# A change to a kernel

A Trainium2 kernel in Tile for eight cores. Each change is traced through the code before it is run; then its result is given, and at the end why.

## The inputs

From the reference program:

~~~python
D_MODEL = 1024
BATCH = 1
SEQ = 1024
DEPTH = 2
N_CONV_LAYERS = DEPTH // 2
N_ATTN_LAYERS = DEPTH - N_CONV_LAYERS
N_HEADS = 8
HEAD_DIM = D_MODEL // (2 * N_HEADS)
V_HEAD_DIM = 2 * HEAD_DIM
CONV_WIDTH = 31
FFN_CONV_WIDTH = 3
D_FF = ((8 * D_MODEL // 3 + 255) // 256) * 256
N_BUCKETS = 32
MAX_DISTANCE = 128
MAX_EXACT = N_BUCKETS // 2
Q_BLOCK = 128
EPS = 1e-6
kernel_name = "yoco_conformer_diffattn_hybrid"
_drawn_inputs = setup_float32
def setup_float32(seed: int = 0) -> dict:
    key = jax.random.key(0)
    ks = jax.random.split(key, 25)
    f32 = jnp.float32
    def nrm(k, shape, s):
        return jax.random.normal(k, shape, f32) * s
    D, F, H, A, Bn = D_MODEL, D_FF, N_HEADS, N_CONV_LAYERS, N_ATTN_LAYERS
    return {
        "x": nrm(ks[0], (BATCH, SEQ, D), 1.0),
        "c": nrm(ks[1], (BATCH, D), 1.0),
        "mod_w": nrm(ks[2], (DEPTH, D, 6 * D), D ** -0.5),
        "mod_b": nrm(ks[3], (DEPTH, 6 * D), 0.02),
        "norm_g": 1.0 + nrm(ks[4], (DEPTH, 4, D), 0.05),
        "cm_w1": nrm(ks[5], (A, D, 2 * D), D ** -0.5),
        "cm_b1": nrm(ks[6], (A, 2 * D), 0.02),
        "cm_dw": nrm(ks[7], (A, CONV_WIDTH, D), CONV_WIDTH ** -0.5),
        "cm_dwb": nrm(ks[8], (A, D), 0.02),
        "cm_ln_g": 1.0 + nrm(ks[9], (A, D), 0.05),
        "cm_ln_b": nrm(ks[10], (A, D), 0.02),
        "cm_w2": nrm(ks[11], (A, D, D), D ** -0.5),
        "cm_b2": nrm(ks[12], (A, D), 0.02),
        "kv_norm_g": 1.0 + nrm(ks[13], (D,), 0.05),
        "w_k": nrm(ks[14], (D, H * 2 * HEAD_DIM), D ** -0.5),
        "w_v": nrm(ks[15], (D, H * V_HEAD_DIM), D ** -0.5),
        "w_q": nrm(ks[16], (Bn, D, H * 2 * HEAD_DIM), D ** -0.5),
        "lam": nrm(ks[17], (Bn, 4, HEAD_DIM), 0.1),
        "subln_g": 1.0 + nrm(ks[18], (Bn, V_HEAD_DIM), 0.05),
        "w_o": nrm(ks[19], (Bn, H * V_HEAD_DIM, D), (H * V_HEAD_DIM) ** -0.5),
        "rel_bias": nrm(ks[20], (N_BUCKETS, H), 0.5),
        "ffn_w_in": nrm(ks[21], (DEPTH, D, 2 * F), D ** -0.5),
        "ffn_dw": nrm(ks[22], (DEPTH, FFN_CONV_WIDTH, 2 * F), FFN_CONV_WIDTH ** -0.5),
        "ffn_dwb": nrm(ks[23], (DEPTH, 2 * F), 0.02),
        "ffn_w_out": nrm(ks[24], (DEPTH, F, D), F ** -0.5),
    }
def setup_float32(seed=0):
    import zlib
    import numpy as np
    out = dict(_drawn_inputs(seed))
    spreads = {}
    factors = {'cm_b1': 4.677, 'cm_ln_b': 3.483, 'lam': 3.822, 'ffn_dwb': 3.51}
    for name, (base, spread) in spreads.items():
        noise = np.random.default_rng([zlib.crc32(name.encode()), seed]).standard_normal(out[name].shape)
        drawn = base * np.exp(spread * noise) if base else spread * noise
        out[name] = __import__('jax').numpy.asarray(drawn.astype(out[name].dtype))
    for name, factor in factors.items():
        out[name] = (out[name] * factor).astype(out[name].dtype)
    return out
def setup_inputs():
    return {k: jnp.asarray(v).astype(jnp.bfloat16) for k, v in setup_float32(0).items()}
~~~

## The kernel

This version passes the check below. Parts that the changes do not touch are left out, as marked.

~~~python
import math
import numpy as np
import concourse.bass as bass
from concourse import mybir
from concourse.libnrt import PhysicalAddress
from concourse.replica_groups import get_dma_mask_from_physical, logical_to_physical_core_id
BF = mybir.dt.bfloat16
I32 = mybir.dt.int32
F32 = mybir.dt.float32
ACTF = mybir.ActivationFunctionType
ALU = mybir.AluOpType
AX = mybir.AxisListType
D = 1024
S = 1024
KT = 8
P = 128
F = 2816
NJ = 22
EPS = 1e-6
GROUPS = [list(range(8))]
ALL = ("core_a", "core_b", "hbm")
def input_shard_spec():
    return {
        "x": (None, ALL, None),
        "c": (None, ALL),
        "mod_w": (None, ALL, None),
        "cm_dw": (None, None, ALL),
        "cm_dwb": (None, ALL),
        "w_k": (None, ALL),
        "w_v": (None, ALL),
        "w_q": (None, None, ALL),
        "rel_bias": (None, ALL),
    }
def _bucket(n):
    if n < 16:
        return n
    large = 16 + int(
        np.float32(np.log(np.float32(n) / np.float32(16)))
        / np.float32(math.log(128 / 16))
        * np.float32(16)
    )
    return min(large, 31)
def _bias_onehot():
    oh = np.zeros((32, 384), np.float32)
    mask = np.zeros((1, 384), np.float32)
    for m in range(384):
        n = 255 - m
        if n < 0:
            mask[0, m] = -1e30
        else:
            oh[_bucket(n), m] += 1.0
            oh[31, m] -= 1.0
    return oh, mask
def kernel(tc, ins, outs):
# ... lines 55 to 62 left out
    tscr = nc.dram_tensor("bias_scratch", [1, 384], BF)
    lam_init = 0.8 - 0.6 * math.exp(-0.3)
    pid = nc.partition_id()
    V = nc.vector
    A = nc.scalar
    G = nc.gpsimd
    PE = nc.tensor
    def act(out, in_, func, **kw):
        return A.activation(out, in_, func, **kw)
    with tc.sbuf_pool(name="const", bufs=1) as cp, tc.sbuf_pool(name="wts", bufs=1) as wp, tc.sbuf_pool(
        name="work", bufs=1
    ) as sp:
        conv_guard = tc.sbuf_pool(name="convp", bufs=1)
        cvp = conv_guard.__enter__()
        x_rows = sp.tile([P, D], BF, name="x_rows")
        nc.sync.dma_start(out=x_rows[:], in_=ins["x"][0, :, :])
        ident = cp.tile([P, P], BF, name="ident")
        A.dma_start(out=ident[:], in_=ident_d[:, :])
        c_col = cp.tile([P, 1], BF, name="c_col")
        A.dma_start(out=c_col[:], in_=ins["c"][0:1, :].rearrange("o p -> p o"))
        mw_et = wp.tile([P, 2048], BF, name="mw_e", tag="ffnw", bufs=12)
        mw_e = mw_et[:]
        nc.sync.dma_start(out=mw_e, in_=ins["mod_w"][0, :, 0:2048])
        vA = cp.tile([P, P], BF, name="vA")
        vB = cp.tile([P, P], BF, name="vB")
        vM = cp.tile([96, P], BF, name="vM")
        dwx = cp.tile([32, 4, 32], BF, name="dwx")
        V.memset(dwx[:, 0, :], 0.0)
        def rows(ap, n):
            return ap.rearrange("(r p) -> r p", p=P)
# ... lines 93 to 96 left out
        G.dma_start(out=vA[66:67, :], in_=ins["cm_dwb"][0:1, :])
# ... lines 98 to 101 left out
        w1x = wp.tile([P, 2, KT, 256], BF, name="w1x", tag="ffnw", bufs=12)
        w1, w1s = w1x[:, 0], w1x[:, 1]
        for h in range(2):
            nc.sync.dma_start(
                out=w1[:, :, h * P : (h + 1) * P],
                in_=ins["cm_w1"][0, :, bass.ds(pid * P + h * D, P)].rearrange("(k p) c -> p k c", p=P),
            )
        nc.sync.dma_start(
            out=vA[64:66, :], in_=ins["cm_b1"][0, :].rearrange("(h c) -> h c", h=2)[:, bass.ds(pid * P, P)]
        )
        ones = cp.tile([P, P], BF, name="ones")
        V.memset(ones[:], 1.0)
        onesf = cp.tile([1, P], F32, name="onesf")
        V.memset(onesf[:], 1.0)
        nhalf = cp.tile([P, 8], F32, name="nhalf")
        V.memset(nhalf[:], -0.5)
        identf = cp.tile([P, P], F32, name="identf")
        V.tensor_copy(identf[:], ident[:])
        def behind(ins, first):
            tc.add_manual_dep(
                ins.ins,
                first.ins.name,
                mybir.DependencyInfo(mybir.DependencyClass.NoSync, mybir.DependencyReason.DATA),
                reason="bank opener",
            )
        scr = cp.tile([8, 8], BF, name="gate_scr")
        def gate(src):
            gate.n += 1
            return nc.sync.dma_start(out=scr[gate.n : gate.n + 1, 0:2], in_=src)
        gate.n = -1
        def load(g, out, in_):
            d = nc.sync.dma_start(out=out, in_=in_)
            behind(d, g)
            return d
        win = [[None] * 11, [None] * 11]
        wout = [[None] * 6, [None] * 6]
        def ffn_load(gate, l, lo, hi, part=(0, 1)):
            last = gate
            for c in range(lo, hi):
                if c < 11:
                    t = win[l][c]
                    if t is None:
                        t = wp.tile([P, KT, 512], BF, name=f"win{l}_{c}", tag="ffnw", bufs=12)
# ... lines 145 to 151 left out
                else:
                    c -= 11
                    n = 4 if c < 5 else 2
                    t = wp.tile([P, 4, D], BF, name=f"wout{l}_{c}", tag="ffnw", bufs=12)
                    for kk in range(0, n, 2):
# ... lines 157 to 161 left out
                        )
                    wout[l][c] = t
            return last
        def bcast_collective(out, inp, pat, kind):
            with tc.collective(replica_groups=GROUPS, shared_outs=[out], sems=1) as cc:
                (recv,) = cc.sems
                inc = cc.remote_dma_broadcast_einops(out, inp, remote_sem=recv, **{kind: pat})
                cc.wait_inc(recv, inc, acquire=[out])
        grep = cp.tile([P, D], F32, name="grep")
        def gather(parts):
            with tc.collective(replica_groups=GROUPS, shared_outs=[p[0] for p in parts], sems=len(parts)) as cc:
                incs = [
                    cc.remote_dma_broadcast_einops(o, i, remote_sem=r, **{(k or ["repeat"])[0]: pat})
                    for (o, i, pat, *k), r in zip(parts, cc.sems)
                ]
                for p, n, r in zip(parts, incs, cc.sems):
                    cc.wait_inc(r, n, acquire=[p[0]])
        def rstd_col(ss, n, name):
            w = ss.shape[1]
            r = sp.tile([P, w], F32, name=f"r_{name}", tag="rc", bufs=4)
            V.tensor_scalar(r[:], ss, 1.0 / n, EPS, ALU.mult, ALU.add)
            return powhalf(r, w, name)
        def powhalf(r, w, name):
            y = sp.tile([P, w], F32, name=f"y_{name}", tag="ryc", bufs=4)
            powhalf.last = G.tensor_tensor(y[:], r[:], nhalf[:, 0:w], ALU.pow)
            return y
        def spread(dst, col):
            return PE.matmul(dst, col.broadcast_to([P, P]), identf[:], start=True, stop=True)
        def bc(ap2, n):
            return ap2.unsqueeze(1).broadcast_to([P, n, P])
        uT = cvp.tile([P, 31 + S], BF, name="uT")
        V.memset(uT[:, 0:31], 0.0)
        x4 = cvp.tile([P, 4, 1052], BF, name="x4")
        t4 = cvp.tile([P, 32, 32], BF, name="t4")
        with tc.psum_pool(name="psA", bufs=1) as pp:
            ssq = sp.tile([P, 1], F32, name="ssq")
            junk = sp.tile([P, D], BF, name="junk", tag="big", bufs=2)
            V.scalar_tensor_tensor(junk[:], x_rows[:], 1.0, x_rows[:], ALU.mult, ALU.mult, accum_out=ssq[:])
            xms0 = sp.tile([P, 1], F32, name="xms0")
            V.tensor_scalar(xms0[:], ssq[:], 1.0 / D, EPS, ALU.mult, ALU.add)
            rs0 = powhalf(xms0, 1, "x0")
            xn = sp.tile([P, D], BF, name="xn_rows", tag="big", bufs=2)
            xnT = sp.tile([P, KT, P], BF, name="xnT0", tag="xnT", bufs=2)
            for h in range(2):
                V.tensor_scalar(xn[:, h * 512 : (h + 1) * 512], x_rows[:, h * 512 : (h + 1) * 512], rs0[:, 0:1], None, ALU.mult)
                pt = pp.tile([P, 4, P], F32, name="pt", tag="a", bufs=4)
# ... lines 208 to 211 left out
            cact = cp.tile([P, 1], BF, name="cact")
            act(cact[:], c_col[:], ACTF.Silu)
            pm = pp.tile([P, 512], F32, name="pm_e", tag="b", bufs=2)
            for t in range(16):
                PE.matmul(pm[:, t : t + 1], mw_e[:, t * P : (t + 1) * P], cact[:], start=True, stop=True)
            mpe = cp.tile([P, 16], F32, name="mpe")
            V.tensor_copy(mpe[:], pm[:, 0:16])
            mge = cp.tile([P, 8, 16], F32, name="mge")
            xg = [sp.tile([P, 8, 2, P], BF, name=f"xg0_{h}", tag=f"xg{h}", bufs=1) for h in range(4)]
            gather(
                [(mge[:], mpe[:], "R p f -> S p R f")]
                + [(xg[h][:], xnT[:, 2 * h : 2 * h + 2, :], "R p k f -> S p R k f") for h in range(4)]
            )
            pv = pp.tile([P, 512], F32, name="pv", tag="b", bufs=2)
# ... lines 226 to 228 left out
            cA = cp.tile([P, 195], F32, name="cA")
            behind(V.tensor_copy(cA[:], pv[:, 0:195]), lastc)
            ng = lambda l, i: cA[:, (l * 4 + i) * 8 : (l * 4 + i) * 8 + 8]
            dwbc = cA[:, 66:67]
            mb = cA[:, 67:163]
            dcl = cA[:, 163:195]
            M = cp.tile([P, 96], F32, name="M")
            V.tensor_reduce(M[:, 0:16], mge[:].rearrange("p r t -> p t r"), AX.X, ALU.add)
            V.tensor_tensor(M[:, 0:16], M[:, 0:16], mb[:, 0:16], ALU.add)
            mv = lambda l, s: M[:, l * 48 + s * 8 : l * 48 + s * 8 + 8]
            Am0 = cp.tile([P, 8], F32, name="Am0")
            V.scalar_tensor_tensor(Am0[:], mv(0, 1), 1.0, ng(0, 0), ALU.add, ALU.mult)
            shb0 = cp.tile([P, 8], BF, name="shb0")
# ... lines 242 to 247 left out
            pb = pp.tile([P, 512], F32, name="pb", tag="b", bufs=2)
# ... lines 249 to 251 left out
            bab = cp.tile([P, 2], F32, name="bab")
            V.tensor_tensor(bab[:], pb[:, 0:2], cA[:, 64:66], ALU.add)
            hbg = cp.tile([P, 1], F32, name="hbg")
            hb = V.tensor_scalar(hbg[:], bab[:, 1:2], 0.5, None, ALU.mult)
            msk = cp.tile([P, 32], F32, name="msk")
# ... lines 257 to 265 left out
            wm = pp.tile([P, 512], F32, name="warm0", tag="a", bufs=4)
# ... lines 267 to 269 left out
            for h in range(4):
                for s in range(2):
                    for m in (1, 0):
                        if h == 0:
                            pu[s, m] = pp.tile([P, 512], F32, name=f"pu{s}{m}", tag="a", bufs=4)
                        for k in range(2):
                            kk = h * 2 + k
                            PE.matmul(
                                pu[s, m][:],
                                w1s[:, kk, m * P : (m + 1) * P],
                                xg[h][:, s * 4 : s * 4 + 4, k, :],
                                start=(kk == 0),
                                stop=(kk == 7),
                            )
            g1 = gate(xg[0][0:1, 0, 0, 0:2])
            lnb_rows = [("cm_ln_g", 0), ("cm_ln_b", 8)]
            mwr = wp.tile([P, 4096], BF, name="mwr", tag="ffnw", bufs=12)
# ... lines 287 to 292 left out
            anti = cp.tile([P, P], BF, name="anti")
            load(g1, anti[:], anti_d[:, :])
            oh = cp.tile([32, 384], BF, name="oh")
            load(g1, oh[:], oh_d[:, :])
            mrow = cp.tile([1, 384], F32, name="mrow")
            load(g1, mrow[:], mask_d[:, :])
            relc = cp.tile([32, 1], BF, name="relc")
            load(g1, relc[:], ins["rel_bias"][:, :])
            lamr = cp.tile([1, 256], BF, name="lamr")
            load(g1, lamr[:], ins["lam"][0:1, :, :].rearrange("o a b -> o (a b)"))
            b2row = cp.tile([1, D], BF, name="b2row")
            load(g1, b2row[:], ins["cm_b2"][0:1, :])
            vF = cp.tile([88, 4, P], BF, name="vF")
            load(g1, vF[:, 0:3, :], ins["ffn_dw"][:, :, :].rearrange("l t (j p) -> (l t j) p", p=P).rearrange("(i r) p -> r i p", r=88))
            load(g1, vF[:, 3, :], ins["ffn_dwb"][:, :].rearrange("l (j p) -> (l j) p", p=P))
            w2 = wp.tile([P, KT, D], BF, name="w2", tag="wo")
            def w2_load(g, k):
                load(g, w2[:, k : k + 2, :], ins["cm_w2"][0, k * P : (k + 2) * P, :].rearrange("(k p) c -> p k c", p=P))
# ... lines 311 to 313 left out
            cu = cvp.tile([P, S], BF, name="cu")
            for s in range(2):
                th = cvp.tile([P, 512], BF, name="th", tag="th", bufs=2)
                act(th[:], pu[s, 1][:], ACTF.Tanh, bias=hbg[:], scale=0.5)
                av = cvp.tile([P, 512], BF, name="av", tag="av", bufs=2)
                V.tensor_scalar(av[:], pu[s, 0][:], bab[:, 0:1], None, ALU.add)
                V.scalar_tensor_tensor(uT[:, 31 + s * 512 : 31 + (s + 1) * 512], th[:], 1.0, av[:], ALU.add, ALU.mult)
                lo, hi = (0, 540) if s == 0 else (540, 1052)
                for g in range(4):
                    for i in range(4):
                        dst = x4[i * 32 : (i + 1) * 32, g, lo:hi]
                        src = uT[g * 32 : (g + 1) * 32, lo + i : hi + i]
                        e = (g * 4 + i) % 16
                        if e in (3, 7, 11, 15):
                            act(dst, src, ACTF.Copy)
                        elif e in (1, 9):
                            G.tensor_copy(dst, src)
                        else:
                            V.tensor_copy(dst, src)
            pm2 = pp.tile([P, 512], F32, name="pm_r", tag="b", bufs=2)
            for t in range(32):
                PE.matmul(pm2[:, t : t + 1], mwr[:, t * P : (t + 1) * P], cact[:], start=True, stop=True)
            mpr = cp.tile([P, 32], F32, name="mpr")
            V.tensor_copy(mpr[:], pm2[:, 0:32])
            mgr = cp.tile([P, 8, 32], F32, name="mgr")
            for s in range(2):
                pcs = pp.tile([P, 512], F32, name=f"pc{s}", tag="b", bufs=2)
# ... lines 341 to 351 left out
            cg = sp.tile([P, KT, P], BF, name="cg", tag="xg0", bufs=1)
# ... lines 353 to 358 left out
            pf = pp.tile([P, 512], F32, name="pf", tag="b", bufs=2)
# ... lines 360 to 362 left out
            cF = cp.tile([P, 377], F32, name="cF")
            V.tensor_copy(cF[:], pf[:, 0:377])
            pbias = pp.tile([1, 384], F32, name="pbias", tag="b", bufs=2)
            PE.matmul(pbias[:], relc[:], oh[:], start=True, stop=True)
            trow = cp.tile([1, 384], BF, name="trow")
            V.tensor_tensor(trow[:], pbias[:], mrow[:], ALU.add)
            brev = cp.tile([P, 256], BF, name="brev")
            lp = cp.tile([1, 2, 64], F32, name="lp")
            lv = lamr[:].rearrange("o (a b c) -> o a b c", a=2, b=2)
            V.tensor_tensor(lp[:], lv[:, :, 0, :], lv[:, :, 1, :], ALU.mult)
            ls = cp.tile([1, 2], F32, name="ls")
            V.tensor_reduce(ls[:], lp[:], AX.X, ALU.add)
            lng, lnb, kvg, subg = (cF[:, 352:360], cF[:, 360:368], cF[:, 368:376], cF[:, 376:377])
            sqc = sp.tile([P, KT, P], BF, name="sqc", tag="big", bufs=2)
# ... lines 377 to 380 left out
            pst = pp.tile([P, 2], F32, name="pst", tag="b", bufs=2)
# ... lines 382 to 385 left out
            mo = cvp.tile([P, 2], F32, name="mo")
            V.tensor_scalar(mo[:, 0:1], pst[:, 0:1], 1.0 / D, None, ALU.mult)
            V.tensor_scalar(mo[:, 1:2], pst[:, 1:2], 1.0 / D, EPS, ALU.mult, ALU.add)
            var = cvp.tile([P, 1], F32, name="var")
            V.scalar_tensor_tensor(var[:], mo[:, 0:1], mo[:, 0:1], mo[:, 1:2], ALU.mult, ALU.subtract)
            V.tensor_scalar(var[:], var[:], -1.0, EPS, ALU.mult, ALU.max)
            lrs = powhalf(var, 1, "ln")
            ln_pow = powhalf.last
            mu = pp.tile([P, P], F32, name="mu", tag="a", bufs=4)[:]
            musp = spread(mu, mo[:, 0:1])
            wm = pp.tile([P, 512], F32, name="warm1", tag="a", bufs=4)
            for _ in range(8):
                behind(PE.matmul(wm[:, 0:P], ident[:], ones[:], start=True, stop=True), musp)
            lrb = pp.tile([P, P], F32, name="lrb", tag="a", bufs=4)[:]
# ... lines 400 to 402 left out
            ctr = sp.tile([P, KT, P], F32, name="ctr", tag="f32t", bufs=1)
            ctn = cvp.tile([P, KT, P], F32, name="ctn")
            act_u = sp.tile([P, KT, P], BF, name="act_u", tag="xg1", bufs=1)
            for h in range(2):
                ks = slice(h * 4, h * 4 + 4)
                V.tensor_tensor(ctr[:, ks, :], cg[:, ks, :], bc(mu, 4), ALU.subtract)
            for h in range(2):
                ks = slice(h * 4, h * 4 + 4)
                lctn = V.tensor_tensor(ctn[:, ks, :], ctr[:, ks, :], bc(lrb, 4), ALU.mult)
                for k in range(h * 4, h * 4 + 4):
                    act(act_u[:, k, :], ctn[:, k, :], ACTF.Silu, bias=lnb[:, k : k + 1], scale=lng[:, k : k + 1])
            Gm, Af, Gf = {}, {}, {}
            def gains(l, lo, src, first):
                w = src.shape[2]
                m = V.tensor_reduce(M[:, lo : lo + w], src.rearrange("p r t -> p t r"), AX.X, ALU.add)
                behind(m, first)
                V.tensor_tensor(M[:, lo : lo + w], M[:, lo : lo + w], mb[:, lo : lo + w], ALU.add)
                for dst, s, i in ((Gm, 2, 1), (Gf, 5, 3)):
                    dst[l] = cp.tile([P, 8], F32, name=f"G{s}_{l}")
                    V.tensor_tensor(dst[l][:], mv(l, s), ng(l, i), ALU.mult)
                Af[l] = cp.tile([P, 8], F32, name=f"Af_{l}")
                V.scalar_tensor_tensor(Af[l][:], mv(l, 4), 1.0, ng(l, 2), ALU.add, ALU.mult)
            gains(0, 16, mgr[:], lctn)
        conv_guard.__exit__(None, None, None)
        hg = [cp.tile([P, 9, 16], BF, name=f"hg{l}") for l in range(2)]
        for l in range(2):
            V.memset(hg[l][:, 0, :], 0.0)
        CH = ((0, 512), (512, 768), (768, 1024))
        def rowproj(pp, src, wt, nk, x, bias_row=None, outer=0, after_pe=None, hook=None):
            y = [pp.tile([P, 512], F32, name=f"yr{c}", tag="gv", bufs=4) for c in range(3)]
            yg = sp.tile([P, D], F32, name="yg", tag="f32t", bufs=1)
            jk = [sp.tile([P, D], BF, name=f"jk{i}", tag="big", bufs=2) for i in range(2)]
            st = sp.tile([P, 3, 3], F32, name="st", tag="rst", bufs=2)
            tot = sp.tile([P, 3], F32, name="tot", tag="rtot", bufs=2)
            def mm(k, c):
                lo, hi = CH[c]
                return PE.matmul(y[c][:, 0 : hi - lo], src(k), wt(k, lo, hi), start=(k == 0 and bias_row is None), stop=(k == nk - 1))
            if bias_row is not None:
                for c, (lo, hi) in enumerate(CH):
                    PE.matmul(y[c][:, 0 : hi - lo], ones[0:1, :], bias_row[:, lo:hi], start=True, stop=False)
            for k in range(outer):
                for c in range(3):
                    mm(k, c)
            la = lv = None
            def on_a(m):
                nonlocal la
                if la is not None:
                    behind(m, la)
                la = m
            def sg(c):
                lo, hi = CH[c]
                on_a(act(jk[0][:, lo:hi], yg[:, lo:hi], ACTF.Square, accum_out=st[:, c, 1:2]))
            for c, (lo, hi) in enumerate(CH):
                for k in range(outer, nk):
                    lp_ = mm(k, c)
                yc = y[c][:, 0 : hi - lo]
                on_a(act(jk[0][:, lo:hi], yc, ACTF.Square, accum_out=st[:, c, 0:1]))
                m = V.tensor_tensor(yg[:, lo:hi], yc, grep[:, lo:hi], ALU.mult)
                if lv is not None:
                    behind(m, lv)
                lv = V.scalar_tensor_tensor(
                    jk[1][:, lo:hi], yg[:, lo:hi], 2.0, x[:, lo:hi], ALU.mult, ALU.mult, accum_out=st[:, c, 2:3]
                )
                behind(lv, m)
                if c == 0:
                    sg(0)
                if c == 1:
                    G.tensor_tensor(tot[:, 0:1], st[:, 0, 0:1], st[:, 1, 0:1], ALU.add)
                    G.tensor_scalar(tot[:, 0:1], tot[:, 0:1], EPS * D, None, ALU.add)
            sg(1)
            sg(2)
            proj.last_act = la
            return yg, st, tot, lp_, la, lv
        def proj():
            pass
        def warm(pp, n, first, shape=[P, P], tag="gv"):
            w = pp.tile(shape, F32, name="warm", tag=tag, bufs=4)
            for _ in range(n):
                m = PE.matmul(w[:, 0:P], ident[:], ones[:], start=True, stop=True)
                behind(m, first)
            return m
        def gain_rows(pp, Gc, first, tag="st"):
            out = []
            for h in range(2):
                pg = pp.tile([P, 512], F32, name="pg", tag=tag, bufs=4)
                for j in range(4):
                    m = spread(pg[:, j * P : (j + 1) * P], Gc[:, h * 4 + j : h * 4 + j + 1])
                    if first is not None:
                        behind(m, first)
                out.append(pg)
            return out, m
        def stats(pr, xms, name):
            yg, st, tot, _, la, lv = pr
            r = sp.tile([P, 1], F32, name=f"r_{name}", tag="rc", bufs=4)
            m = G.tensor_scalar(r[:], st[:, 2, 0:1], tot[:, 0:1], 1.0 / D, ALU.add, ALU.mult)
            rs = powhalf(r, 1, name)
            if xms is None:
                return rs, None, lv
            bt = sp.tile([P, 2], F32, name=f"bt_{name}", tag="cf", bufs=2)
            behind(G.tensor_tensor(tot[:, 1:3], st[:, 0, 1:3], st[:, 1, 1:3], ALU.add), powhalf.last)
            G.tensor_tensor(bt[:], st[:, 2, 1:3], tot[:, 1:3], ALU.add)
            v = sp.tile([P, 1], F32, name=f"v_{name}", tag="vv1", bufs=2)
            G.tensor_scalar(v[:], bt[:, 0:1], rs[:], bt[:, 1:2], ALU.mult, ALU.add)
            G.tensor_scalar(v[:], v[:], rs[:], 1.0 / D, ALU.mult, ALU.mult)
            G.tensor_scalar(v[:], v[:], xms[:, 0:1], EPS, ALU.add, ALU.max)
            return rs, powhalf(v, 1, f"{name}2"), lv
        def residual(pp, pr, x, xms, name, filler):
            yg, st, tot, lp_, la, _ = pr
            rs, r2, lv = stats(pr, xms, name)
            lf = filler(lp_)
            xn = sp.tile([P, D], F32, name=f"x_{name}", tag="xr", bufs=2)
            xb = sp.tile([P, D], BF, name=f"xb_{name}", tag="big", bufs=2)
            pt = []
            for h in range(2):
                cs = slice(h * 512, h * 512 + 512)
                m = V.scalar_tensor_tensor(xn[:, cs], yg[:, cs], rs[:, 0:1], x[:, cs], ALU.mult, ALU.add)
                behind(m, lv)
                lv = m
            for h in range(2):
                cs = slice(h * 512, h * 512 + 512)
                if h == 0:
                    m = act(xb[:, cs], xn[:, cs], ACTF.Copy, scale=r2[:, 0:1])
                    behind(m, la)
                else:
                    m = V.tensor_scalar(xb[:, cs], xn[:, cs], r2[:, 0:1], None, ALU.mult)
                    behind(m, lv)
                    lv = m
                p = pp.tile([P, 4, P], F32, name="ptx", tag="st", bufs=4)
                for j in range(4):
                    lt = PE.matmul(p[:, j, :], xb[:, (h * 4 + j) * P : (h * 4 + j + 1) * P], ident[:], start=True, stop=True)
                    behind(lt, lf)
                pt.append(p)
            return xn, pt, lv, lt
        def mean_sq(x, name, first):
            jk = sp.tile([P, D], BF, name="jk2", tag="big", bufs=2)
            xm = sp.tile([P, 1], F32, name=f"xm_{name}", tag="xms", bufs=2)
            behind(act(jk[:], x[:], ACTF.Square, accum_out=xm[:]), first)
            m = G.tensor_scalar(xm[:], xm[:], 1.0 / D, EPS, ALU.mult, ALU.add)
            return xm
        def ffn(pp, l, pr, x, xms, parts):
            with tc.sbuf_pool(name=f"ffnp{l}", bufs=1, reuse_waits="tile") as fp:
                return ffn_body(pp, fp, l, pr, x, xms, parts)
        def ffn_body(pp, fp, l, pr, x, xms, parts):
            sh = mv(l, 3)
            ht = fp.tile([P, KT, 130], BF, name=f"ht{l}", tag="ht", bufs=1)
            hx = fp.tile([P, KT, 2], F32, name=f"hx{l}", tag="hx", bufs=1)
            hl = fp.tile([P, KT, 2], BF, name=f"hl{l}", tag="hl", bufs=1)
            pgs = []
            def filler(first):
                g, m = gain_rows(pp, Gf[l], warm(pp, 4, first))
                pgs.extend(g)
                return warm(pp, 12, m)
            x, pt, lv, lt = residual(pp, pr, x, xms, f"h{l}", filler)
            def sv(m):
                nonlocal lv
                behind(m, lv)
                lv = m
                return m
            col = lambda ap, n: ap.unsqueeze(2).broadcast_to([P, n, 2])
            for h in range(2):
                ks = slice(h * 4, h * 4 + 4)
                sv(V.tensor_tensor(hx[:, ks, :], pt[h][:, :, 126:128], col(Af[l][:, ks], 4), ALU.mult))
            sv(V.tensor_tensor(hl[:], hx[:], col(sh, 8), ALU.add))
            bcast_collective(hg[l][:, 1:9, :], hl[:].rearrange("p k t -> p (k t)"), "R p f -> S p R f", "repeat")
            for k in range(KT):
                src = pt[k // 4][:, k % 4, :]
                if k > 3:
                    sv(V.tensor_scalar(ht[:, k, 2:130], src, Af[l][:, k : k + 1], sh[:, k : k + 1], ALU.mult, ALU.add))
                else:
                    lht = act(ht[:, k, 2:130], src, ACTF.Identity, bias=sh[:, k : k + 1], scale=Af[l][:, k : k + 1])
            sv(V.tensor_copy(ht[:, :, 0:2], hg[l][:, bass.ds(pid, 1), :].rearrange("p o (k t) -> p (o k) t", t=2)))
            for h in range(2):
                la = act(grep[:, h * 512 : h * 512 + 512], pgs[h][:], ACTF.Copy)
# ... lines 576 to 579 left out
            u2 = fp.tile([P, NJ, P], BF, name=f"u2_{l}", tag="u2", bufs=1)
            dcol = lambda tap, j: cF[:, l * 132 + tap * 44 + j : l * 132 + tap * 44 + j + 1]
            bcol = lambda j: cF[:, 264 + l * 44 + j : 264 + l * 44 + j + 1]
            for j in range(NJ):
                c, o = j // 2, (j % 2) * P
                pu = pp.tile([P, 2, 130], F32, name="pgv", tag="gv", bufs=4)
# ... lines 586 to 590 left out
                tt = fp.tile([P, 2, P], F32, name="tt", tag="tt", bufs=3)
                for h in range(2):
                    jj = h * NJ + j
                    act(tt[:, h, :], pu[:, h, 2:130], ACTF.Identity, bias=bcol(jj), scale=dcol(2, jj))
                    V.scalar_tensor_tensor(tt[:, h, :], pu[:, h, 1:129], dcol(1, jj), tt[:, h, :], ALU.mult, ALU.add)
                    V.scalar_tensor_tensor(tt[:, h, :], pu[:, h, 0:128], dcol(0, jj), tt[:, h, :], ALU.mult, ALU.add)
                sg = fp.tile([P, P], F32, name="sg", tag="sg", bufs=3)
                act(sg[:], tt[:, 0, :], ACTF.Silu)
                G.tensor_tensor(u2[:, j, :], sg[:], tt[:, 1, :], ALU.mult)
            y = rowproj(pp, lambda k: u2[:, k, :], lambda k, lo, hi: wout[l][k // 4][:, k % 4, lo:hi], NJ, x, outer=16)
            if l == 1:
                return final(pp, fp, y, x)
            mw1 = [wp.tile([P, 4096 - 2048 * i], BF, name=f"mw1_{i}", tag="ffnw", bufs=12) for i in range(2)]
            for h in range(3):
                g3 = load(g3, mw1[h // 2][:, (h % 2) * 2048 : (h % 2 + 1) * 2048], ins["mod_w"][1, :, h * 2048 : (h + 1) * 2048])
            load(g3, tscr[:, :], trow[:])
            load(g3, brev[:], bass.AP(tscr, 0, [[1, P], [1, 256]]))
            mp1 = cp.tile([P, 48], F32, name="mp1")
            le = cp.tile([1, 2], F32, name="le")
            def hook(first):
                pm1 = pp.tile([P, 512], F32, name="pm_1", tag="st", bufs=4)
                first = warm(pp, 8, first)
                for t in range(48):
                    m = PE.matmul(pm1[:, t : t + 1], mw1[t // 32][:, (t % 32) * P : (t % 32 + 1) * P], cact[:], start=True, stop=True)
                    behind(m, first)
                c = act(mp1[:], pm1[:, 0:48], ACTF.Copy)
                behind(c, y[4])
                behind(act(le[:], ls[:], ACTF.Exp), c)
                return warm(pp, 26, m)
            xb = sp.tile([P, KT, P], BF, name="xb_a", tag="xnT", bufs=2)
            x, pt, lv, lt = residual(pp, y, x, xms, "fr0", hook)
            for i in range(4):
                ks = slice(2 * i, 2 * i + 2)
                src = pt[i // 2][:, (i % 2) * 2 : (i % 2) * 2 + 2, :]
                if i < 2:
                    proj.last_act = act(xb[:, ks, :], src, ACTF.Copy)
                else:
                    m = V.tensor_copy(xb[:, ks, :], src)
                    behind(m, lv)
                    lv = m
            warm(pp, 24, lt)
            return x, xb, lv, g3, mp1, le
        def final(pp, fp, pr, x):
            yg = pr[0]
            rs, _, lv = stats(pr, None, "fin")
            xo = fp.tile([P, 4, 256], BF, name="xo")
            fin = [sp.tile([P, 8, 256], BF, name=f"fin{h}", tag=f"xg{h}", bufs=1) for h in range(4)]
            for h in range(4):
                V.memset(fin[h][:], 0.0)
            for h in range(4):
                cs = slice(h * 256, h * 256 + 256)
                m = V.scalar_tensor_tensor(xo[:, h, :], yg[:, cs], rs[:, 0:1], x[:, cs], ALU.mult, ALU.add)
                behind(m, lv)
                lv = m
            with tc.collective(replica_groups=GROUPS, shared_outs=[f[:] for f in fin], sems=4) as cc:
                for arm in tc.SwitchCoreId([mybir.EngineType.Pool]):
                    rank = arm.logical % 8
                    node = arm.node_id_4
                    phys = lambda r: logical_to_physical_core_id(arm.logical - rank + r, node)
                    to = PhysicalAddress.from_phys(phys(0), node_id=node)
                    for h in range(4):
                        cc.remote_dma(
                            fin[h][:, rank, :],
                            xo[:, h, :],
                            remote_sem=cc.sems[h],
                            pid=to.pnc,
                            routing_id=to.rid,
                            dma_engine_mask=get_dma_mask_from_physical(phys(rank), to.phys),
                        )
                    if rank == 0:
                        inc = sum(bin(get_dma_mask_from_physical(phys(r), to.phys)).count("1") for r in range(8))
                        for h in range(4):
                            cc.wait_inc(cc.sems[h], inc, acquire=[fin[h][:]])
            for h in range(4):
                nc.sync.dma_start(
                    out=outs[0][0, :, h * 256 : (h + 1) * 256].rearrange("(r p) f -> p r f", p=P), in_=fin[h][:]
                )
        with tc.psum_pool(name="psB", bufs=1) as pp:
            pgs, _ = gain_rows(pp, Gm[0], None)
            for h in range(2):
                V.tensor_copy(grep[:, h * 512 : h * 512 + 512], pgs[h][:])
            y = rowproj(pp, lambda k: act_u[:, k, :], lambda k, lo, hi: w2[:, k, lo:hi], KT, x_rows, bias_row=b2row)
            x2, xb, xbl, g3, mp1, le = ffn(pp, 0, y, x_rows, xms0, 6)
            mg1 = cp.tile([P, 8, 48], F32, name="mg1")
            xg = [sp.tile([P, 8, 2, P], BF, name=f"xg1_{h}", tag=f"xg{h}", bufs=1) for h in range(4)]
            gather(
                [(mg1[:], mp1[:], "R p f -> S p R f")]
                + [(xg[h][:], xb[:, 2 * h : 2 * h + 2, :], "R p k f -> S p R k f") for h in range(4)]
            )
        wq = wp.tile([P, KT, P], BF, name="wq")
        wk = wp.tile([P, KT, P], BF, name="wk")
        wv = wp.tile([P, KT, P], BF, name="wv")
        for t, src in ((wk, ins["w_k"][:, :]), (wq, ins["w_q"][0, :, :]), (wv, ins["w_v"][:, :])):
            load(g3, t[:], src.rearrange("(k p) c -> p k c", p=P))
        at_guard = tc.sbuf_pool(name="attp", bufs=1, reuse_waits="tile")
        ap_ = at_guard.__enter__()
        g4 = gate(xb[0:1, 7, 0:2])
        wo = wp.tile([P, KT, D], BF, name="wo", tag="wo")
# ... lines 689 to 691 left out
        oT = ap_.tile([P, S], BF, name="oT")
        so = cp.tile([P, 1], F32, name="so")
        dsil = cp.tile([P, 1], F32, name="dsil")
        epsc = cp.tile([P, 1], F32, name="epsc")
        V.memset(epsc[:], EPS)
        oq = ap_.tile([P, 8, P], BF, name="oq")
        oss = ap_.tile([P, 8], F32, name="oss")
        with tc.psum_pool(name="psC", bufs=1) as pp:
            lastof = {}
            def seq(e, m):
                if e in lastof:
                    behind(m, lastof[e])
                lastof[e] = m
                return m
            nlam = cp.tile([1, 1], F32, name="nlam")
            wqs = wp.tile([P, KT, P], BF, name="wqs")
            behind(V.tensor_tensor(nlam[:], le[:, 1:2], le[:, 0:1], ALU.subtract), xbl)
            def fold(t, d, col):
                for k in range(KT):
                    if k % 2:
                        fold.a = act(d[:, k, :], t[:, k, :], ACTF.Copy, scale=col[:, k : k + 1])
                        behind(fold.a, proj.last_act)
                    else:
                        m = V.tensor_scalar(d[:, k, :], t[:, k, :], col[:, k : k + 1], None, ALU.mult)
                        behind(m, xbl)
                return m
            fold(wk, wk, kvg)
            gains(1, 48, mg1[:], fold(wv, wv, kvg))
            Am1 = cp.tile([P, 8], F32, name="Am1")
            V.scalar_tensor_tensor(Am1[:], mv(1, 1), 1.0, ng(1, 0), ALU.add, ALU.mult)
            V.tensor_scalar(Am1[:], Am1[:], 0.125, None, ALU.mult)
            shb1 = cp.tile([P, 8], BF, name="shb1")
# ... lines 724 to 729 left out
            bq = cp.tile([P, 1], F32, name="bq")
            nlamc = cp.tile([P, 1], F32, name="nlamc")
            kT = ap_.tile([P, S], BF, name="kT")
            qT = ap_.tile([P, S], BF, name="qT")
            vv = ap_.tile([P, KT, P], BF, name="vv")
            pkq, pv_, op_ = {}, {}, {}
            def qk(h, i, wt):
                if h == 0:
                    pkq[i] = pp.tile([P, S], F32, name=f"pkq{i}", tag="s", bufs=2)
                for s in range(2):
                    for k in range(h * 2, h * 2 + 2):
                        seq("pe", PE.matmul(
                            pkq[i][:, s * 512 : (s + 1) * 512], wt[:, k, :], xg[h][:, s * 4 : s * 4 + 4, k % 2, :], start=(k == 0), stop=(k == 7)
                        ))
            def vproj(h):
                for s in range(2):
                    if h == 0:
                        pv_[s] = pp.tile([P, 4, P], F32, name="pvv", tag="pa", bufs=2)
                    for r in range(4):
                        for k in range(h * 2, h * 2 + 2):
                            seq("pe", PE.matmul(
                                pv_[s][:, r, :],
                                xg[h][:, s * 4 + r, k % 2, :],
                                wv[:, k, :],
                                start=(k == 0 and r == 0),
# ... lines 755 to 763 left out
            pbl = pp.tile([P, 512], F32, name="pbl", tag="po", bufs=1)
# ... lines 765 to 777 left out
            ORDER = (7, 1, 5, 3, 6, 2, 4, 0)
            class Q:
                pass
            st = {}
            def score(qb, c):
                n = (qb + 1) * P
                b = st.setdefault(qb, Q())
                if c == 0:
                    b.s, b.mx, b.l, b.p = [], [], [], []
                s_ = pp.tile([P, S], F32, name=f"s{c}", tag="s", bufs=2)
                r0 = c * 64
                for ch in range(0, n, 512):
                    w = min(512, n - ch)
                    lo = max(ch, (qb - 1) * P, 0)
                    hi = ch + w
                    near = lo < hi
                    seq("pe", PE.matmul(
                        s_[:, ch : ch + w],
                        qT[r0 : r0 + 64, qb * P : (qb + 1) * P],
                        kT[r0 : r0 + 64, ch : ch + w],
                        start=True,
                        stop=not near,
                    ))
                    if near:
                        off = lo - (qb - 1) * P
                        seq("pe", PE.matmul(s_[:, lo:hi], anti[:], brev[:, off : off + hi - lo], start=False, stop=True))
                b.s.append(s_)
            def rowmax(qb, c):
                b, n = st[qb], (qb + 1) * P
                mx = ap_.tile([P, 1], F32, name="mx", tag="mx", bufs=4)
                seq("v", V.tensor_reduce(mx[:], b.s[c][:, 0:n], AX.X, ALU.max, negate=True))
                b.mx.append(mx)
            def expo(qb, c):
                b, n = st[qb], (qb + 1) * P
                l = ap_.tile([P, 1], F32, name="l", tag="l", bufs=6)
                pr = ap_.tile([P, S], BF, name=f"pr{c}", tag="pr", bufs=5)
                seq("a", act(pr[:, 0:n], b.s[c][:, 0:n], ACTF.Exp, bias=b.mx[c][:], accum_out=l[:]))
                b.l.append(l)
                b.p.append(pr)
            def diag(qb):
                b = st[qb]
                b.dg = ap_.tile([P, 2, P], BF, name="dg", tag="dg", bufs=3)
                for c in range(2):
                    rl = ap_.tile([P, 1], F32, name="rl", tag="rl", bufs=4)
                    seq("v", V.reciprocal(rl[:], b.l[c][:]))
                    if c == 0:
                        m = V.tensor_scalar(b.dg[:, c, :], ident[:], rl[:, 0:1], None, ALU.mult)
                    else:
                        m = V.tensor_scalar(b.dg[:, c, :], ident[:], rl[:, 0:1], nlamc[:, 0:1], ALU.mult, ALU.mult)
                    seq("v", m)
            def mix(qb):
                b = st[qb]
                b.aT = ap_.tile([P, KT, P], BF, name="aT", tag="aT", bufs=2)
                b.pa = []
                for g in range(0, qb + 1, 4):
                    m = min(4, qb + 1 - g)
                    pa = pp.tile([P, 4, P], F32, name="pa", tag="pa", bufs=2)
# ... lines 835 to 840 left out
            def evac(qb, part):
                b = st[qb]
                for g, m, pa in b.pa:
                    if part == "a" and g == 0:
                        seq("a", act(b.aT[:, g : g + m, :], pa[:, 0:m, :], ACTF.Copy))
                    if part == "v" and g:
                        seq("v", V.tensor_copy(b.aT[:, g : g + m, :], pa[:, 0:m, :]))
            def value(qb):
                b = st[qb]
                b.po = pp.tile([P, 512], F32, name="po", tag="po", bufs=1)
                for kb in range(qb + 1):
                    seq("pe", PE.matmul(b.po[:, 0:P], b.aT[:, kb, :], vv[:, kb, :], start=(kb == 0), stop=(kb == qb)))
                seq("v", V.tensor_copy(oq[:, ORDER.index(qb), :], b.po[:, 0:P]))
            def sumsq(qb):
                i = ORDER.index(qb)
                jk = ap_.tile([P, P], BF, name="jk", tag="jk", bufs=1)
                seq("a", act(jk[:], st[qb].po[:, 0:P], ACTF.Square, accum_out=oss[:, i : i + 1]))
            orow = {}
            def head_rms(lo, hi):
                r = sp.tile([P, hi - lo], F32, name=f"r_o{lo}", tag="rc", bufs=4)
                seq("v", V.tensor_scalar(r[:], oss[:, lo:hi], 1.0 / P, EPS, ALU.mult, ALU.add))
                orow[lo] = powhalf(r, hi - lo, f"o{lo}")
            def head_out(lo, hi):
                od = ap_.tile([P, 4, P], BF, name="od", tag="od", bufs=1)
                pot = pp.tile([P, 4, P], F32, name="pot", tag="pa", bufs=2)
                par = ORDER[lo] % 2
                v = oT[:].rearrange("p (a b f) -> p a b f", b=2, f=P)[:, :, par, :]
                for i in range(lo, hi):
                    seq("v", V.tensor_scalar(od[:, i - lo, :], ident[:], orow[lo][:, i - lo : i - lo + 1], None, ALU.mult))
                for i in range(lo, hi):
                    seq("pe", PE.matmul(pot[:, ORDER[i] // 2, :], oq[:, i, :], od[:, i - lo, :], start=True, stop=True))
                a = sorted(ORDER[i] // 2 for i in range(lo, hi))
                sl = slice(a[0], a[-1] + 1)
                return seq("a", act(v[:, sl, :], pot[:, sl, :], ACTF.Copy, scale=so[:, 0:1]))
            score(7, 0)
# ... lines 876 to 884 left out
            for h in range(2):
                pg = pp.tile([P, 512], F32, name="pg", tag=("w", "po")[h], bufs=1)
# ... lines 887 to 889 left out
            wt_ = pp.tile([P, 512], F32, name="wrm", tag="w", bufs=1)
            def busy(n):
                for _ in range(n):
                    seq("pe", PE.matmul(wt_[:], ident[:], kT[:, 0:512], start=True, stop=True))
            for i in range(8):
# ... lines 895 to 897 left out
                p2 = ORDER[i - 2] if i > 1 else None
                if nx is not None:
                    score(nx, 0)
                    rowmax(nx, 0)
                    expo(nx, 0)
                diag(qb)
                if p1 is not None:
                    mix(p1)
                    evac(p1, "a")
                else:
                    for h in range(2):
                        seq("a", act(grep[:, h * 512 : h * 512 + 512], pgs[h][:], ACTF.Copy))
                if nx is not None:
                    score(nx, 1)
                    rowmax(nx, 1)
                    expo(nx, 1)
                if p1 is not None:
                    evac(p1, "v")
                if p2 is not None:
                    value(p2)
                    sumsq(p2)
# ... lines 919 to 935 left out
        og = sp.tile([P, KT, P], BF, name="og", tag="xg0", bufs=1)
        bcast_collective(og[:], oT[:].rearrange("p (s f) -> p s f", s=8), "R p S f -> S p R f", "rearrange")
        with tc.psum_pool(name="psD", bufs=1) as pp:
            warm(pp, 24, lastpe)
            y = rowproj(pp, lambda k: og[:, k, :], lambda k, lo, hi: wo[:, k, lo:hi], KT, x2)
            ffn_load(gate(oT[0:1, 0:2]), 1, 10, 12)
            at_guard.__exit__(None, None, None)
            ffn(pp, 1, y, x2, xm2, 12)
~~~

## The check

Each version is built for the chip and then run in the instruction-level simulator with its race detector on. The run must end, and the outputs must be finite and agree with the reference within bounds. A version can fail by a data race, a semaphore race, a deadlock, NaN or inf, wrong values, a read of memory that it has not written, or a refusal by the build. The simulator fills memory that was never written with NaN and refuses most reads of bytes that still belong to an earlier tile. Tile gives a tile its slot at its first write; tiles of one tag take their slots in the order in which the code first writes them, while other ready work may be reordered; a deadlock over slots is found when the kernel is built. The race detector takes semaphore waits and drains, with what follows from them, as order. Queue order serves between TensorE's matmuls and transposes, except in the row-tile case below; on another engine it does not order a compute instruction's write after an earlier compute instruction's read, whatever the distance. It also counts as data races, when nothing orders them, two engines on one PSUM bank and 32-partition quadrant, reads included; two matmuls from different row tiles of one tiling mode into one bank and quadrant; and two Pool instructions in which different Q7 cores both read or both write the same 16 partitions, the cores being counted from each operand's start partition. A wait on an engine's compute instruction covers its earlier compute instructions. Most reads of SBUF or PSUM bytes last written under another tensor's name are refused, padding included.

## Change 1, to the kernel above

~~~diff
--- before.py
+++ after.py
@@ -428,7 +428,7 @@
         for l in range(2):
             V.memset(hg[l][:, 0, :], 0.0)
         CH = ((0, 512), (512, 768), (768, 1024))
-        def rowproj(pp, src, wt, nk, x, bias_row=None, outer=0, after_pe=None, hook=None):
+        def rowproj(pp, src, wt, nk, x, bias_row=None, outer=0, rms_only=False):
             y = [pp.tile([P, 512], F32, name=f"yr{c}", tag="gv", bufs=4) for c in range(3)]
             yg = sp.tile([P, D], F32, name="yg", tag="f32t", bufs=1)
             jk = [sp.tile([P, D], BF, name=f"jk{i}", tag="big", bufs=2) for i in range(2)]
@@ -452,6 +452,9 @@
             def sg(c):
                 lo, hi = CH[c]
                 on_a(act(jk[0][:, lo:hi], yg[:, lo:hi], ACTF.Square, accum_out=st[:, c, 1:2]))
+            def early_sum():
+                G.tensor_tensor(tot[:, 0:1], st[:, 0, 0:1], st[:, 1, 0:1], ALU.add)
+                G.tensor_scalar(tot[:, 0:1], tot[:, 0:1], EPS * D, None, ALU.add)
             for c, (lo, hi) in enumerate(CH):
                 for k in range(outer, nk):
                     lp_ = mm(k, c)
@@ -460,17 +463,21 @@
                 m = V.tensor_tensor(yg[:, lo:hi], yc, grep[:, lo:hi], ALU.mult)
                 if lv is not None:
                     behind(m, lv)
+                lv = m
+                if rms_only:
+                    if c == 1:
+                        early_sum()
+                    continue
                 lv = V.scalar_tensor_tensor(
                     jk[1][:, lo:hi], yg[:, lo:hi], 2.0, x[:, lo:hi], ALU.mult, ALU.mult, accum_out=st[:, c, 2:3]
                 )
                 behind(lv, m)
-                if c == 0:
+                if c == 1:
+                    early_sum()
                     sg(0)
-                if c == 1:
-                    G.tensor_tensor(tot[:, 0:1], st[:, 0, 0:1], st[:, 1, 0:1], ALU.add)
-                    G.tensor_scalar(tot[:, 0:1], tot[:, 0:1], EPS * D, None, ALU.add)
-            sg(1)
-            sg(2)
+            if not rms_only:
+                sg(1)
+                sg(2)
             proj.last_act = la
             return yg, st, tot, lp_, la, lv
         def proj():
@@ -597,7 +604,7 @@
                 sg = fp.tile([P, P], F32, name="sg", tag="sg", bufs=3)
                 act(sg[:], tt[:, 0, :], ACTF.Silu)
                 G.tensor_tensor(u2[:, j, :], sg[:], tt[:, 1, :], ALU.mult)
-            y = rowproj(pp, lambda k: u2[:, k, :], lambda k, lo, hi: wout[l][k // 4][:, k % 4, lo:hi], NJ, x, outer=16)
+            y = rowproj(pp, lambda k: u2[:, k, :], lambda k, lo, hi: wout[l][k // 4][:, k % 4, lo:hi], NJ, x, outer=16, rms_only=l == 1)
             if l == 1:
                 return final(pp, fp, y, x)
             mw1 = [wp.tile([P, 4096 - 2048 * i], BF, name=f"mw1_{i}", tag="ffnw", bufs=12) for i in range(2)]
@@ -633,22 +640,20 @@
         def final(pp, fp, pr, x):
             yg = pr[0]
             rs, _, lv = stats(pr, None, "fin")
-            xo = fp.tile([P, 4, 256], BF, name="xo")
-            fin = [sp.tile([P, 8, 256], BF, name=f"fin{h}", tag=f"xg{h}", bufs=1) for h in range(4)]
-            for h in range(4):
-                V.memset(fin[h][:], 0.0)
-            for h in range(4):
-                cs = slice(h * 256, h * 256 + 256)
+            xo = fp.tile([P, 2, 512], BF, name="xo")
+            fin = [wp.tile([P, 8, 512], BF, name=f"fin{h}", tag="ffnw", bufs=12) for h in range(2)]
+            for h in range(2):
+                cs = slice(h * 512, h * 512 + 512)
                 m = V.scalar_tensor_tensor(xo[:, h, :], yg[:, cs], rs[:, 0:1], x[:, cs], ALU.mult, ALU.add)
                 behind(m, lv)
                 lv = m
-            with tc.collective(replica_groups=GROUPS, shared_outs=[f[:] for f in fin], sems=4) as cc:
+            with tc.collective(replica_groups=GROUPS, shared_outs=[f[:] for f in fin], sems=2) as cc:
                 for arm in tc.SwitchCoreId([mybir.EngineType.Pool]):
                     rank = arm.logical % 8
                     node = arm.node_id_4
                     phys = lambda r: logical_to_physical_core_id(arm.logical - rank + r, node)
                     to = PhysicalAddress.from_phys(phys(0), node_id=node)
-                    for h in range(4):
+                    for h in range(2):
                         cc.remote_dma(
                             fin[h][:, rank, :],
                             xo[:, h, :],
@@ -659,12 +664,13 @@
                         )
                     if rank == 0:
                         inc = sum(bin(get_dma_mask_from_physical(phys(r), to.phys)).count("1") for r in range(8))
-                        for h in range(4):
+                        for h in range(2):
                             cc.wait_inc(cc.sems[h], inc, acquire=[fin[h][:]])
-            for h in range(4):
-                nc.sync.dma_start(
-                    out=outs[0][0, :, h * 256 : (h + 1) * 256].rearrange("(r p) f -> p r f", p=P), in_=fin[h][:]
-                )
+            with tc.If(pid == 0):
+                for h in range(2):
+                    nc.sync.dma_start(
+                        out=outs[0][0, :, h * 512 : (h + 1) * 512].rearrange("(r p) f -> p r f", p=P), in_=fin[h][:]
+                    )
         with tc.psum_pool(name="psB", bufs=1) as pp:
             pgs, _ = gain_rows(pp, Gm[0], None)
             for h in range(2):
~~~

### Trace

1. The hunks, in order.
 - `rowproj` signature: the unused `after_pe` and `hook` go, and `rms_only=False` comes.
 - New helper `early_sum()`: the two Pool instructions on `tot[:, 0:1]`, reading `st[:, 0, 0:1]` and `st[:, 1, 0:1]`.
 - Chunk loop: `lv = m` after the `yg` product. With `rms_only`, the dot product with `x` and the `sg` squares are skipped. Otherwise `sg(0)` moves from c=0 to c=1, after `early_sum()`.
 - FFN call: `rms_only=l == 1`.
 - `final`: `xo` becomes [P,2,512]. `fin` becomes two [P,8,512] tiles in `wp`, tag `ffnw`, instead of four in `sp` tags `xg0`..`xg3`. The memsets go. There are two semaphores, two remote DMAs and two waits.
 - Output: two DMAs on sync, inside `tc.If(pid == 0)`.

2. Signature. The printed callers pass `bias_row=b2row`, `outer=16` or nothing beyond `x`. None passes `after_pe` or `hook`; the `hook` in `ffn_body` goes to `residual`. The removed names have no printed user.

3. `rowproj` with `rms_only` False (three calls: conv output, FFN 0, attention output).
 - c=0: ACT squares y0 into `st[:,0,0:1]`; V writes `yg[:,0:512]`, then the dot product into `st[:,0,2:3]`. `lv` passes through `m` to the dot product, and `behind(lv, m)` agrees with program order.
 - c=1: the same on 512:768, then `early_sum()` and `sg(0)`, which reads `yg[:,0:512]` written at c=0.
 - c=2: 768:1024, then `sg(1)` and `sg(2)`.
 All nine cells of `st` are written, as `stats` needs for `st[:, 0, 1:3]`, `st[:, 1, 1:3]` and `st[:, 2, 1:3]`.

4. Could the moved `sg(0)` make a cycle of scheduling edges? The ACT chain from `on_a` is now square y0, square y1, square yg0, square y2, yg1, yg2. Each edge points back to an instruction created earlier, and square yg0 needs only the V product of c=0. No edge points forward, so the chain is acyclic. `jk[0][:,0:512]` is written twice on ACT, by two writes that Tile tracks as a dependency.

5. `early_sum` on Pool. Its first instruction reads two ACT accumulators and writes `tot[:,0:1]`; its second updates that in place. Start partition is 0 for all operands, so each Q7 core stays on its own 16 partitions. V may be writing `st[:,1,2:3]` meanwhile, which is a different column. Operands are SBUF, legal for Pool.

6. `rms_only` True (l=1). Written cells: `st[:,0..2,0:1]`. Unwritten: columns 1 and 2. Does `final` read them? It calls `stats(pr, None, "fin")`. There the first instruction is `G.tensor_scalar(r[:], st[:, 2, 0:1], tot[:, 0:1], 1.0 / D, ALU.add, ALU.mult)`, then `powhalf`, then `if xms is None: return rs, None, lv`. Only column 0 of chunk 2 and `tot[:,0:1]` are read. `tot[:,1:3]` is unwritten and unread.
 The value is (sum of squares + EPS·D)/D, to the power -0.5, as before.

7. `jk[1]` at l=1 is created but never written. Tile gives a slot at first write, so it takes no `big` slot and no later tile waits on it. `proj.last_act = la` holds the last square, and `lv` the c=2 product, so `behind(m, lv)` in `final` has a valid instruction. The `yg` read for `xo` is the product with `grep` over all three chunks, and `continue` comes after that product.

8. Space and slot size for `fin`. Each tile is 8·512·2 = 8192 bytes per partition. Other `ffnw` tiles: `win` 8·512·2 = 8192, `wout` 4·1024·2 = 8192, `mwr` 4096·2 = 8192. The slot size does not grow. `xo` stays at 2·512·2 = 2048 bytes.

9. Can the two `fin` tiles obtain slots? Tiles of l=1 with this tag are 11 `win` and 6 `wout`, over 12 slots. They are followed in code by `fin0` and `fin1`. All six `wout1` tiles are read by the final `rowproj`, and all 11 `win1` by the earlier FFN loop. With at most six `wout1` live, six slots have been released by finished `win1` readers. The readers of `win1` do not depend on `fin`, so no circular wait arises. Some `ffn_load` calls sit in left-out lines (partly left out), but every l=1 weight must be loaded before the code that reads it, which precedes `final`.

10. Can a peer write into core 0's slot while core 0 still multiplies from the `win1` tile there? The collective lists `shared_outs=[f[:] for f in fin]`, and collectives have ready signals for which peers wait. `mge`, the `xg` tiles and `og` are likewise recycled or fresh tiles whose first write is a collective, with no memset ahead, so first writing by a collective is something this construct serves. `fin` now also gets its slot there. The difference is that this one writes from `SwitchCoreId` arms, with `cc.remote_dma` instead of the broadcast form. The declared `shared_outs` stand outside the arms, so the readiness belongs to the collective as a whole. This stays a small uncertainty.

11. Remote writes and counts. On rank 0, 3 and 7 the loops run h=0,1, sending `xo[:, h, :]` ([P,512]) to `fin[h][:, rank, :]` ([P,512]), shapes equal. Ranks write disjoint 1024-byte strips 0..7, which fill the 8192 bytes. `inc` sums the mask bits of eight senders for one DMA each; each semaphore still receives one DMA per sender. Two semaphores serve h=0 and 1. The wait is for the full sum, so no partial increment meets it, and core 0 sends to itself too.

12. What did the removed memsets protect? On cores 1..7 nothing arrives in `fin`, yet the old code copied all of `fin` to `outs` there; the zeros made that read defined. Now those cores never read `fin`, since the DMAs are inside `tc.If(pid == 0)`. On core 0 all eight strips are written before the wait passes. The bytes read are written under the name `fin`, by remote DMAs into its strips.

13. Is the guard consistent with the arm? `pid = nc.partition_id()` chooses the shard in `bass.ds(pid * P, P)` and rank is `arm.logical % 8`; logical core 0 has both 0. `tc.If` takes a comparison of a runtime value. Waits of the sync DMAs on the acquire of `fin` precede or enter the block, which Tile schedules as a unit after its dependencies.

14. Cores 1..7 now leave `outs` unwritten. Before, they wrote zeros there, while only core 0 wrote the result. A check that compared every core's own output with the reference would have refused the earlier version, so the compared copy is core 0's. If the copies were summed, unwritten NaN would matter; no printed line shows a sum. This is a residual risk.

15. Output mapping. `outs[0][0, :, h*512:(h+1)*512]` as `(r p) f -> p r f` matches `fin[h]` [p, r, f], with r the rank owning rows r·128 on. Columns 0:512 and 512:1024 match `cs` for `xo`.

16. Weighing. No printed line gives a certain fault. The riskiest new access is the remote write into a recycled `ffnw` slot; `shared_outs` and the ready signals close it. The risk of reading unwritten `fin` is closed by `tc.If(pid == 0)`, and of unwritten `st` columns by the early return in `stats`. The forecast is that the version passes, with the unwritten outputs of the other cores and the arm-local first write as the remaining doubts.

Verdict before the run: it passes the check (chance of passing: 77 in 100).

### Result

The version passed the check.

## Why change 1 passed

A near version read memory that it had not written, or went out of bounds:

~~~text
concourse.bass_interp.WorkerFailure: Worker process crashed during simulation: 2 (exit code 1), 4 (exit code 1), 6 (exit code 1), 7 (exit code 1)
Worker 2 raised RuntimeError: Attempt to read data for sbuf tensor fin0_3249 (id: 385) accessed memory that's potentially conflicting with
- win1_5_1734 (line 144, id: 188)
(The other workers' errors are in this exception's `raised`, and on stderr.)
~~~

From that version to this one:

~~~diff
--- before.py
+++ after.py
@@ -667,8 +667,9 @@
                         for h in range(2):
                             cc.wait_inc(cc.sems[h], inc, acquire=[fin[h][:]])
-            for h in range(2):
-                nc.sync.dma_start(
-                    out=outs[0][0, :, h * 512 : (h + 1) * 512].rearrange("(r p) f -> p r f", p=P), in_=fin[h][:]
-                )
+            with tc.If(pid == 0):
+                for h in range(2):
+                    nc.sync.dma_start(
+                        out=outs[0][0, :, h * 512 : (h + 1) * 512].rearrange("(r p) f -> p r f", p=P), in_=fin[h][:]
+                    )
         with tc.psum_pool(name="psB", bufs=1) as pp:
             pgs, _ = gain_rows(pp, Gm[0], None)
~~~

The likeliest place to break was the copy of `fin` to `outs`. The new `fin` tiles use tag `ffnw`, whose slots earlier hold `win1` weights, and no memset fills them. The `cc.remote_dma` calls address only `phys(0)`, so eight strips `fin[h][:, rank, :]` arrive on core 0 and none on the others.

The deciding rule comes from the check and the message: most reads of SBUF or PSUM bytes last written under another tensor's name are refused, the output DMA's read of `fin` among them. The near version issued both output DMAs on every core. Workers 2, 4, 6 and 7 crashed, and worker 2 names `fin0_3249` against `win1_5_1734`: the weight bytes still in the slot. For the other three the pair is not printed; the same cause is likely.

`with tc.If(pid == 0):` removes that read wherever nothing was written. On core 0 eight strips of 512 bf16 columns, 1024 bytes each, cover the 8192 bytes. `cc.wait_inc(..., acquire=[fin[h][:]])` itself executes nothing; it makes core 0's later reads of `fin` wait for the count from eight senders.

In the kernel before the change, the unguarded copy was safe because `V.memset(fin[h][:], 0.0)` ran on every core. The pass settles nothing about the chip; that is not run.

The trace in hindsight. The forecast was right. Step 12 decided it: it asked what the removed memsets had protected and closed the read with the guard, and the near version's message confirms that reading. Step 6 also closed a real risk, the unwritten `st` columns, by the early return in `stats`.

The result settles step 10's doubt (a first write by remote DMA into a recycled `ffnw` slot) and step 14's (cores 1 to 7 leaving `outs` unwritten) for this checker. Step 14's account of which copy is compared was an inference from the earlier version, and no printed line states it. Step 9 rested partly on the left-out `ffn_load` lines; the message's `fin0` and `win1_5` pair fits the slot reuse it described.

To carry over. When a change drops the memset of a receive buffer that only one core's peers fill, check every core's later read of it: on the cores that receive nothing, the recycled slot still holds another tile's bytes unless the read is guarded.
